# A change to a kernel

A Trainium2 kernel in Tile. Each change is traced through the code before it is run; then its result is given, and at the end why.

## The inputs

From the reference program:

~~~python
D_MODEL = 1024
BATCH = 1
SEQ = 512
DEPTH = 2
N_META = 16
POOL_WIDTH = D_MODEL // 2
POOL_WINDOWS = (2, 4, 8, 16)
POOL_GROUPS = len(POOL_WINDOWS)
POOL_GROUP_DIM = POOL_WIDTH // POOL_GROUPS
N_HEADS = 8
QK_NOPE_DIM = 64
QK_ROPE_DIM = 32
QK_HEAD_DIM = QK_NOPE_DIM + QK_ROPE_DIM
V_HEAD_DIM = 64
MLA_WIDTH = N_HEADS * V_HEAD_DIM
KV_LORA_RANK = 256
Q_LORA_RANK = 768
ROPE_THETA = 10000.0
NORM_EPS = 1e-6
Q_BLOCK = 128
MASK_VALUE = -1e30
IN_SPLITS = (POOL_WIDTH, POOL_WIDTH, Q_LORA_RANK, KV_LORA_RANK, QK_ROPE_DIM, MLA_WIDTH, D_MODEL, D_MODEL)
D_IN = sum(IN_SPLITS)
IN_SPLIT_POINTS = tuple(int(v) for v in np.cumsum(IN_SPLITS)[:-1])
DEPTH_2 = 1
N_ATTN_HEADS = 8
SUB_HEAD_DIM = 64
V_HEAD_DIM_2 = 2 * SUB_HEAD_DIM
ATTN_WIDTH = N_ATTN_HEADS * V_HEAD_DIM_2
LAMBDA_BASE = 0.8
LAMBDA_AMP = 0.6
LAMBDA_RATE = 0.3
LRU_WIDTH = 1024
LRU_BLOCKS = 8
LRU_BLOCK_DIM = LRU_WIDTH // LRU_BLOCKS
CONV_WIDTH = 4
CONV_PAD_LEFT = (CONV_WIDTH - 1) // 2
LRU_C = 8.0
def setup_inputs(seed=0):
    out = dict(first_inputs(seed))
    for name, value in second_inputs(seed + 1).items():
        if name != "x":
            out[name + "_2"] = value
    return out
def setup_inputs(seed=0):
    import zlib
    import numpy as np
    out = dict(_drawn_inputs(seed))
    spreads = {}
    factors = {'norm_gain': 3.384,
     'pool_scale': 7.432,
     'q_a_norm_gain': 8.0,
     'kv_a_norm_gain': 8.0,
     'q_norm_gain': 8.0,
     'k_norm_gain': 8.0,
     'b_gates_2': 47.126,
     'q_norm_gain_2': 24.272,
     'k_norm_gain_2': 12.934,
     'attn_subln_gain_2': 109.695,
     'lru_ba_2': 200.0,
     'lru_bi_2': 200.0,
     'norm2_gain_2': 9.779,
     'b_group_router_2': 34.634,
     'b_expert_router_2': 44.8,
     'norm1_gain_2': 3.254,
     'lambda_q1_2': 6.163,
     'lambda_k1_2': 5.797,
     'lambda_k2_2': 5.626,
     'conv_w_2': 27.728,
     'conv_b_2': 64.0,
     'lru_wa_2': 45.512,
     'lru_wi_2': 43.408,
     'lru_lambda_2': 41.824,
     'w_lru_o_2': 8.0}
    for name, (base, spread) in spreads.items():
        noise = np.random.default_rng([zlib.crc32(name.encode()), seed]).standard_normal(out[name].shape)
        drawn = base * np.exp(spread * noise) if base else spread * noise
        out[name] = __import__('jax').numpy.asarray(drawn.astype(out[name].dtype))
    for name, factor in factors.items():
        out[name] = (out[name] * factor).astype(out[name].dtype)
    return out
~~~

## The kernel

This version passes the check below. Parts that the changes do not touch are left out, as marked.

~~~python
import math
from contextlib import ExitStack, nullcontext
from functools import partial
from itertools import chain
import numpy as np
import concourse.bass as bass
import concourse.tile as tile
from concourse import mybir
F32 = mybir.dt.float32
F32R = mybir.dt.float32r
BF16 = mybir.dt.bfloat16
I32 = mybir.dt.int32
# ... lines 13 to 16 left out
P = 128
D = 1024
KD = D // P
SEQ = 512
META = 16
T = META + SEQ
DEPTH = 2
EPS = 1e-6
POOL_WINDOWS = (2, 4, 8, 16)
HEADS = 8
# ... lines 27 to 35 left out
NT = len(TOK)
FULL = [(0, T // 2), (T // 2, T // 2)]
REAL = [(META, SEQ)]
Q_TILES = [(True, 0), (False, 0), (False, 2), (True, 4), (False, 4), (False, 6)]
# ... lines 40 to 48 left out
class Weights:
# ... lines 50 to 62 left out
    def get(self, i):
        if i in self.split:
            return self.split.pop(i)
# ... lines 66 to 71 left out
class Later:
    def __init__(self, kb, name, n, width=T, dt=F32):
# ... lines 74 to 84 left out
class SquareSums:
    def __init__(self, kb, acc, o, toks, kt):
        self.kb, self.acc, self.o, self.toks, self.kt = kb, acc, o, toks, kt
        self.sum = kb.pair("sum", F32)[:, 0] if toks is TOK2 else kb.med.tile([P, T], F32, name="z", bufs=4)
        self.live = {0: self.sum}
    def tile(self, k):
        if k not in self.live:
            self.live[k] = self.kb.med.tile([P, T], F32, name="sq")
        return self.live[k]
    def done(self, k, off):
        sq = self.live.pop(k)
        self.off = off
        if k:
            self.kb.nc.gpsimd.tensor_tensor(self.sum[:, off:], self.sum[:, off:], sq[:, off:], op=ALU.add)
    def finish(self, acc=None):
        sq = self.sum[:, self.off:] if self.toks is TOK2 else self.sum
        if acc is not None:
            self.acc, self.kb.fresh = acc, True
        self.kb.col_sums(self.acc, self.o, sq, self.toks)
class Builder:
    def __init__(self, tc, A):
        self.tc, self.nc, self.A = tc, tc.nc, A
    def split(self, pool, src, F, th, tl, cap, urgent=True, hpool=None):
        nc = self.nc
        lo = nc.vector
        H = (hpool or pool).tile([P, cap], F32R, name=th)
        L = pool.tile([P, cap], F32R, name=tl)
        with self.tc.high_priority() if urgent else nullcontext():
            nc.scalar.copy(H[:, :F], src)
            lo.tensor_tensor(L[:, :F], src, H[:, :F].bitcast(F32), op=ALU.subtract)
# ... lines 115 to 139 left out
    def pool(self, name, bufs, space=None, side=None):
        kw = {}
        if space is not None:
            kw["space"] = space
        if side is not None:
            kw["side"] = side
        return self.tc.tile_pool(name=name, bufs=bufs, reuse_waits="tile", **kw)
    def pair(self, name, dt, shape=(P, 2, T)):
        return self.big.tile(list(shape), dt, name=f"{name}{self.uid()}", tag="A")
    def tiles(self, name, n, dt=F32):
        out = []
        for i in range(0, n, 2):
            t = self.pair(name, dt)
            out += [t[:, 0], t[:, 1]]
        return out[:n]
    def uid(self):
        self.n = getattr(self, "n", 0) + 1
        return self.n
    def banks(self, stack, name, *counts):
        return [stack.enter_context(self.pool(f"{name}{i}", n, bass.MemoryType.PSUM)) for i, n in enumerate(counts)]
    def psum(self):
        return self.ps.tile([P, 512], F32, name="mm")
    def fm_steps(self, w, kt, mts, xH, xL, cols, evac):
        per = max(1, 1024 // (kt * P))
        cur = None
        for m in range(mts):
            if m % per == 0:
                cur = w.get(m // per)
            wH, wL = [t.rearrange("p (m k c) -> p m k c", m=per, k=kt)[:, m % per] for t in cur]
            for c0, n in cols:
                ps = self.psum()
                for k in range(kt):
                    self.mm3(ps[:, :n], wH[:, k], wL[:, k], xH[k][:, c0:c0 + n], xL[k][:, c0:c0 + n],
                             k == 0, k == kt - 1)
                evac(m, ps[:, :n], c0, n)
            yield
    def fm(self, *a):
        for _ in self.fm_steps(*a):
            pass
    def bcast_cols(self, cols, tiles, out, name):
        nc = self.nc
        o = 0
        for lo in range(0, len(tiles), 4):
            grp = tiles[lo:lo + 4]
            ps = self.psum()
            q = 0
            for j, n in grp:
                nc.tensor.matmul(ps[:, q:q + n], cols[:n, j:j + 1].to_broadcast([n, P]), self.ident[:n, :n],
                                 start=True, stop=True)
                q += n
            nc.vector.tensor_copy(out[:, o:o + q], ps[:, :q])
            o += q
    def const(self):
        nc, cp, G = self.nc, self.cp, self.nc.gpsimd
        self.ident = cp.tile([P, P], F32, name="ident")
        self.ones = cp.tile([P, 2], F32, name="ones")
        jp = cp.tile([P, P], F32, name="jp")
# ... lines 197 to 210 stand in the diff
        self.ident_b = cp.tile([P, P], BF16, name="ident_b")
        G.tensor_copy(self.ident_b, self.ident)
        self.mask_b = cp.tile([P, P], BF16, name="mask_b")
        G.tensor_scalar(self.mask_b, jp, 0.0, NEG, op0=ALU.is_lt, op1=ALU.mult)
        self.mask_m = cp.tile([META, META], F32, name="mask_m")
        G.tensor_scalar(self.mask_m, jp[:META, :META], 0.0, NEG, op0=ALU.is_gt, op1=ALU.mult)
        self.rcnt = cp.tile([P, 16], F32, name="rcnt")
        nc.gpsimd.iota(self.rcnt, pattern=[[1, 16]], base=1, channel_multiplier=0, allow_small_or_imprecise_dtypes=True)
        nc.vector.reciprocal(self.rcnt, self.rcnt)
    def rope1_tables(self):
        nc, cp, A = self.nc, self.cp, self.A
        buf = self.pair("trig", F32).rearrange("p a b -> p (a b)")
        o = [0]
        def take(n, dt=F32):
            t = buf[:, o[0]:o[0] + n]
            o[0] += n
            return t if dt == F32 else t.bitcast(dt)
        def grid():
            return take(NT * 16).rearrange("p (j c) -> p j c", j=NT)
        pi = take(4, I32)
        nc.sync.dma_start(pi, A["positions"])
        pos = take(NT)
        nc.gpsimd.iota(pos[:, 0:1], pattern=[[0, 1]], base=0, channel_multiplier=1,
                       allow_small_or_imprecise_dtypes=True)
        nc.vector.tensor_copy(pos[:, 1:], pi)
        nc.vector.tensor_scalar(pos[:, 1:], pos[:, 1:], float(META), None, op0=ALU.add)
        inv = take(16)
        nc.sync.dma_start(inv, A["inv_freq"].partition_broadcast(P))
        ang, turns, r, ra, sin, cos = [grid() for _ in range(6)]
        for j in range(NT):
            nc.vector.tensor_scalar(ang[:, j], inv, pos[:, j:j + 1], None, op0=ALU.mult)
        magic = 1.5 * 2.0 ** 23
        nc.vector.tensor_scalar(turns, ang, 1.0 / (2 * math.pi), magic, op0=ALU.mult, op1=ALU.add)
        nc.vector.tensor_scalar(turns, turns, -magic, None, op0=ALU.add)
        rest = 2 * math.pi
        src = ang
        for i in range(4):
            if i < 3:
                e = math.floor(math.log2(rest)) - 9
                part = math.floor(rest / 2.0 ** e) * 2.0 ** e
            else:
                part = float(np.float32(rest))
            rest -= part
            nc.vector.scalar_tensor_tensor(r, turns, -part, src, op0=ALU.mult, op1=ALU.add)
            src = r
        lim = 3.1415925
        nc.vector.tensor_scalar(r, r, lim, -lim, op0=ALU.min, op1=ALU.max)
        nc.scalar.activation(sin, r, AF.Sin)
        nc.vector.tensor_scalar(ra, r, -1.0, None, op0=ALU.mult)
        nc.vector.tensor_tensor(ra, ra, r, op=ALU.min)
        nc.vector.tensor_scalar(ra, ra, math.pi / 2, None, op0=ALU.add)
        nc.scalar.activation(cos, ra, AF.Sin)
        self.TC, self.TS = {}, {}
        for l in range(DEPTH):
            g = self.sm.tile([P, ROPE], F32, name="g_k")
            nc.sync.dma_start(g, A["k_norm_gain"][l, 0, NOPE:].partition_broadcast(P))
            C = self.sm.tile([P, NT, ROPE], F32, name=f"TC{l}")
# ... lines 268 to 283 left out
        self.TQ = [self.sm.tile([P, T], F32, name=f"TQ{f}") for f in range(2)]
        def rows():
            for f in range(2):
                for j, (t0, n) in enumerate(TOK):
# ... lines 288 to 291 left out
    def prologue(self, gain, tiles, off, toks, tag):
        nc = self.nc
        V, S = nc.vector, nc.scalar
# ... lines 295 to 298 left out
        def split(k, x):
            S.activation(xH[k], x[:, off:], AF.Copy, scale=gain[:, k:k + 1])
            V.scalar_tensor_tensor(xL[k], x[:, off:], gain[:, k:k + 1], xH[k].bitcast(F32), op0=ALU.mult, op1=ALU.subtract)
# ... lines 302 to 305 left out
    def col_sums(self, acc, o, sq, toks):
        for j in sorted((j for j in range(len(toks)) if toks[j][1]), key=lambda j: -toks[j][1]):
            t0, n = toks[j]
            self.nc.tensor.matmul(acc[:n, o + j:o + j + 1], sq[:, t0:t0 + n], self.ones[:, 0:1],
                                  start=self.fresh, stop=True, skip_group_check=True)
            self.fresh = False
    def layer(self, l, pro, squares, w_ckv):
        nc, A, tc = self.nc, self.A, self.tc
        V, S, E = nc.vector, nc.scalar, nc.tensor
        big, med, sm = self.big, self.med, self.sm
        q_cols = FULL if l == 0 else REAL
        q0 = 0 if l == 0 else META
        q_tok = list(range(NT)) if l == 0 else list(range(1, NT))
        wi = {k: Weights(self, A["w_" + k][l], 1024, 2) for k in W1 if k not in ("k_rope", "c_kv")}
        xH, xL, acc, _, ssx = pro
        gqa = self.col("gqa", A["q_a_norm_gain"][l], KQ)
        gkva = self.col("gkva", A["kv_a_norm_gain"][l], KKV)
        psc = self.col("psc", A["pool_scale"][l], 4)
        gk = self.col("gk96", A["k_gain"][l], 1)
        gq = self.col("gq96", A["q_gain"][l], 1)
        V.tensor_tensor(gk, gk, gq, op=ALU.mult)
        def sums(o):
            sums_of[o].finish()
            s = sm.tile([P, NT], F32, name=f"cols{o}")
            V.memset(s[:, 0:1], 1.0)
            if o < 10 or l == 0:
                V.tensor_copy(s[:META, 0:1], acc[:META, o:o + 1])
            V.tensor_copy(s[:, 1:NT], acc[:, o + 1:o + NT])
            return s
        sums_of = {0: ssx}
        def ev_lat(dst, gain, o, kt, toks):
            ss = SquareSums(self, acc, o, toks, kt)
            sums_of[o] = ss
            def ev(m, ps, c0, n):
                sl = slice(c0, c0 + n)
                S.activation(ss.tile(m)[:, sl], ps, AF.Square)
                S.activation(dst[0][m][:, sl], ps, AF.Copy, scale=gain[:, m:m + 1])
                V.scalar_tensor_tensor(dst[1][m][:, sl], ps, gain[:, m:m + 1], dst[0][m][:, sl].bitcast(F32),
                                       op0=ALU.mult, op1=ALU.subtract)
                if c0 + n == T:
                    ss.done(m, 0 if toks[0][1] else META)
            return ev
        ckvH, ckvL = self.tiles("ckvH", KKV, F32R), self.tiles("ckvL", KKV, F32R)
        self.fm(w_ckv, KD, KKV, xH, xL, FULL, ev_lat((ckvH, ckvL), gkva, 5, KKV, TOK))
        for square in squares:
            square()
        cqH, cqL = self.tiles("cqH", KQ, F32R), self.tiles("cqL", KQ, F32R)
        qtoks = TOK if l == 0 else [(0, 0)] + TOK[1:]
        if l == 0:
            rope_rows = self.rope1_tables()
        steps = self.fm_steps(wi["c_q"], KD, KQ, xH, xL, q_cols, ev_lat((cqH, cqL), gqa, 10, KQ, qtoks))
        for _ in range(3):
            next(steps)
        sx = sums(0)
        vx = sm.tile([P, NT], F32, name="vx")
        V.tensor_scalar(vx, sx, 1.0 / D, EPS, op0=ALU.mult, op1=ALU.add)
        inv = sm.tile([P, NT], F32, name="inv")
        self.rsqrt(inv, vx, [P, NT], sm)
        epsx = sm.tile([P, NT], F32, name="epsx")
        V.tensor_scalar(epsx, vx, EPS, None, op0=ALU.mult)
        skv = sums(5)
        r2kv = sm.tile([P, NT], F32, name="r2kv")
        V.scalar_tensor_tensor(skv, skv, 1.0 / 256, epsx, op0=ALU.mult, op1=ALU.add)
        self.rsqrt(r2kv, skv, [P, NT], sm)
        for _ in steps:
# ... lines 371 to 379 stand in the diff
        w.load(0)
        src = w.raw[0][:, :KD * ROPE].rearrange("p (k c) -> p k c", k=KD)
        wkr = self.wp.tile([P, KD, 2, ROPE], F32R, name="wkr", tag="wh")
        S.copy(wkr[:, :, 0], src)
        V.tensor_tensor(wkr[:, :, 1], src, wkr[:, :, 0].bitcast(F32), op=ALU.subtract)
        wkr = wkr.rearrange("p k h c -> p k (h c)")
        kr = med.tile([2 * ROPE, T], F32, name="sq")
        for c0, n in FULL:
            ps = self.psum()
            for k in range(KD):
                for i, x in enumerate((xH, xL)):
                    E.matmul(ps[:2 * ROPE, :n], wkr[:, k], x[k][:, c0:c0 + n], start=k == i == 0,
                             stop=k == KD - 1 and i == 1)
            S.copy(kr[:, c0:c0 + n], ps[:2 * ROPE, :n])
        kpe = sm.tile([P, NT, ROPE], F32, name="kpe")
        V.memset(kpe[:, 0], 0.0)
        ps = self.psum()
        for j, (t0, n) in enumerate(TOK):
            E.matmul(ps[:n, j * ROPE:(j + 1) * ROPE], kr[:, t0:t0 + n], self.fold, start=True, stop=True)
        V.tensor_scalar(kpe[:META, 0], ps[:META, :ROPE], inv[:META, 0:1], None, op0=ALU.mult)
        V.tensor_tensor(kpe[:, 1:], ps[:, ROPE:NT * ROPE].rearrange("p (j c) -> p j c", c=ROPE),
                        inv[:, 1:, None].to_broadcast([P, NT - 1, ROPE]), op=ALU.mult)
        rot = sm.tile([P, NT, ROPE], F32, name="rot")
        tmp = sm.tile([P, NT, ROPE], F32, name="ropetmp")
        TCk, TSk = self.TC[l], self.TS[l]
        V.tensor_tensor(rot, kpe, TCk, op=ALU.mult)
        V.tensor_tensor(tmp[:, :, :16], kpe[:, :, 16:], TSk[:, :, :16], op=ALU.mult)
        V.tensor_tensor(tmp[:, :, 16:], kpe[:, :, :16], TSk[:, :, 16:], op=ALU.mult)
        V.tensor_tensor(rot, rot, tmp, op=ALU.add)
        tor = tmp
        nc.gpsimd.tensor_copy(tor[:, :, :16], rot[:, :, 16:])
        nc.gpsimd.tensor_copy(tor[:, :, 16:], rot[:, :, :16])
# ... lines 412 to 417 stand in the diff
            t = self.pair("vt", F32, (P, 2, SEQ))
            vt += [t[:, 0], t[:, 1]]
        wkv = Weights(self, A["w_kv_b"][l], 1024, 2)
        sk = sm.tile([P, NT, HEADS], F32, name="sk")
        V.memset(sk[:, 0], 1.0)
        for hf in range(2):
            wH, wL = [t.rearrange("p (k c) -> p k c", k=KKV) for t in wkv.get(hf)]
            hs = slice(4 * hf, 4 * hf + 4)
            for j, (t0, n) in enumerate(TOK):
                ps = self.psum()
                for k in range(KKV):
                    self.mm3(ps[:n], ckvH[k][:, t0:t0 + n], ckvL[k][:, t0:t0 + n], wH[:, k], wL[:, k],
                             k == 0, k == KKV - 1)
                p4 = ps[:n].rearrange("p (h c) -> p h c", h=4)
                S.activation(km[j][:n, hs, :NOPE], p4[:, :, :NOPE], AF.Copy, scale=r2kv[:n, j:j + 1])
                V.tensor_scalar(vt[j][:n, hf * 256:(hf + 1) * 256].rearrange("p (h c) -> p h c", h=4),
                                p4[:, :, NOPE:], r2kv[:n, j:j + 1], None, op0=ALU.mult)
                sqk = med.tile([P, 4, NOPE], F32, name="sqk", tag="pr")
                S.activation(sqk[:n], km[j][:n, hs, :NOPE], AF.Square)
                V.tensor_reduce(sk[:n, j, hs], sqk[:n], axis=AX.X, op=ALU.add)
        V.tensor_tensor(sk, sk, skr[:, :, None].to_broadcast([P, NT, HEADS]), op=ALU.add)
        V.tensor_scalar(sk, sk, 1.0 / QK, EPS, op0=ALU.mult, op1=ALU.add)
        r3k = sm.tile([P, NT, HEADS], F32, name="r3k")
        self.rsqrt(r3k, sk, [P, NT, HEADS], sm)
        for j, (t0, n) in enumerate(TOK):
            r3 = r3k[:n, j, :, None]
            V.tensor_tensor(km[j][:n, :, :NOPE], km[j][:n, :, :NOPE], r3.to_broadcast([n, HEADS, NOPE]), op=ALU.mult)
            for c, t in ((NOPE, rot), (QK, tor)):
                V.tensor_tensor(km[j][:n, :, c:c + ROPE], t[:n, j, None, :].to_broadcast([n, HEADS, ROPE]),
                                r3.to_broadcast([n, HEADS, ROPE]), op=ALU.mult)
        qT = [self.pair("qT", F32, (P, 2, T)) for _ in range(4)]
        live = {}
# ... lines 450 to 456 stand in the diff
                for i in range(4):
                    h = h0 + i
                    rows = slice(i * ROPE, (i + 1) * ROPE)
                    for f, r in enumerate((NOPE, QK)):
                        V.tensor_tensor(qT[h // 2][r:r + ROPE, h % 2, sl], ps[rows], self.TQ[f][rows, sl], op=ALU.mult)
            else:
# ... lines 463 to 481 stand in the diff
        def k_steps():
            for j in [*range(1, NT), 0]:
                t0, n = TOK[j]
                for h0 in (0, 4):
                    ps = self.psum()
                    for i in range(4):
                        E.transpose(ps[:, i * n:(i + 1) * n], km[j][:n, h0 + i, :], self.ident[:n, :n])
                    for i in (0, 2):
                        dst = kT[(h0 + i) // 2][:, :, t0:t0 + n]
                        src = ps[:, i * n:(i + 2) * n].rearrange("p (h t) -> p h t", h=2)
                        if i:
                            V.tensor_scalar(dst, src, gk, None, op0=ALU.mult)
                        else:
                            S.activation(dst, src, AF.Copy, scale=gk)
                yield
        u = self.tiles("u", 4)
        def ev_u(m, ps, c0, n):
            V.tensor_tensor(u[m][:, c0:c0 + n], ps, inv_b[:, c0:c0 + n], op=ALU.mult)
        def ev_silu2(dst):
            def ev(m, ps, c0, n):
                z = dst[m][:, c0:c0 + n]
                th = med.tile([P, T], F32, name="z", bufs=4)
                V.tensor_tensor(z, ps, inv_b[:, c0:c0 + n], op=ALU.mult)
                S.activation(th[:, :n], z, AF.Tanh, scale=0.5)
                V.scalar_tensor_tensor(z, th[:, :n], 1.0, z, op0=ALU.add, op1=ALU.mult)
            return ev
        szm = self.tiles("szm", 4)
        z_steps = self.fm_steps(wi["z_mla"], KD, 4, xH, xL, q_cols, ev_silu2(szm))
# ... lines 510 to 522 stand in the diff
            E.transpose(ps[:n, j * HEADS:(j + 1) * HEADS], qss[:, t0:t0 + n], self.ident[:HEADS, :HEADS])
        if l == 0:
            V.tensor_copy(sb[:META, 0], ps[:META, :HEADS])
        V.tensor_copy(sb[:, 1:], ps[:, HEADS:NT * HEADS].rearrange("p (j h) -> p j h", h=HEADS))
        r3q = sm.tile([P, NT, HEADS], F32, name="r3q")
# ... lines 528 to 534 stand in the diff
            zs = self.tiles("zs", 4)
            yield from self.fm_steps(wi["z_pool"], KD, 4, xH, xL, q_cols, ev_silu2(zs))
            G = nc.gpsimd
            def zt(dt=F32):
                return med.tile([P, T], dt, name="z", bufs=4)
            pp = self.pair("means", F32)
            def mix(g):
                w = POOL_WINDOWS[g]
                s, d, i = u[g], 1, 0
                while d < w:
                    s2 = pp[:, i]
                    i = 1 - i
                    G.tensor_copy(s2[:, :d], s[:, :d])
                    G.tensor_tensor(s2[:, d:], s[:, d:], s[:, :T - d], op=ALU.add)
                    s, d = s2, 2 * d
                x = pp[:, i]
                G.tensor_scalar(x[:, q0:], s[:, q0:], 1.0 / w, None, op0=ALU.mult)
                if l == 0:
                    G.tensor_tensor(x[:, :w - 1], s[:, :w - 1], self.rcnt[:, :w - 1], op=ALU.mult)
                G.tensor_tensor(u[g][:, q0:], x[:, q0:], u[g][:, q0:], op=ALU.subtract)
            def ev_gmla(m, ps, c0, n):
                sl = slice(c0, c0 + n)
                z = zt()
                V.tensor_tensor(z[:, :n], ps, inv_b[:, sl], op=ALU.mult)
                S.activation(gm[m][:, sl], z[:, :n], AF.Tanh, scale=0.5)
            for g in range(4):
                mix(g)
            gates = self.fm_steps(wi["g_mla"], KD, KD, xH, xL, q_cols, ev_gmla)
            wgH, wgL = Weights(self, A["pool_w_group"][l], 512, 1).get(0)
            wgH = wgH.rearrange("p (g c) -> p g c", g=4)
            wgL = wgL.rearrange("p (g c) -> p g c", g=4)
            for g in range(4):
                next(gates)
                yield
                mH, mL = zt(F32R), zt(F32R)
                S.copy(mH[:, q0:], u[g][:, q0:])
                V.tensor_tensor(mL[:, q0:], u[g][:, q0:], mH[:, q0:].bitcast(F32), op=ALU.subtract)
                next(gates)
                yield
                for c0, n in q_cols:
                    sl = slice(c0, c0 + n)
                    ps = self.psum()
                    self.mm3(ps[:, :n], wgH[:, g], wgL[:, g], mH[:, sl], mL[:, sl], True, True)
                    yp = zt()
                    V.scalar_tensor_tensor(yp[:, :n], ps[:, :n], psc[:, g:g + 1], zs[g][:, sl], op0=ALU.mult, op1=ALU.mult)
                    S.activation(ypH[g][:, sl], yp[:, :n], AF.Copy, scale=0.5)
                    V.scalar_tensor_tensor(ypL[g][:, sl], yp[:, :n], 0.5, ypH[g][:, sl].bitcast(F32),
                                           op0=ALU.mult, op1=ALU.subtract)
            def ev_copy(m, ps, c0, n):
                S.copy(part[m][:, c0:c0 + n], ps)
            yield from self.fm_steps(Weights(self, A["pool_w_up"][l], 1024, 2), 4, KD, [ypH[g] for g in range(4)],
                                     [ypL[g] for g in range(4)], q_cols, ev_copy)
            def ev_gpool(m, ps, c0, n):
                sl = slice(c0, c0 + n)
                z = zt()
                V.tensor_tensor(z[:, :n], ps, inv_b[:, sl], op=ALU.mult)
                S.activation(z[:, :n], z[:, :n], AF.Tanh, scale=0.5)
                V.scalar_tensor_tensor(part[m][:, sl], z[:, :n], 1.0, part[m][:, sl], op0=ALU.add, op1=ALU.mult)
            yield from self.fm_steps(wi["g_pool"], KD, KD, xH, xL, q_cols, ev_gpool)
        part, gm, og = Later(self, "part", KD), Later(self, "gm", KD), []
        ypH, ypL = Later(self, "ypH", 4, T, F32R), Later(self, "ypL", 4, T, F32R)
        fill = fillers()
        for step, _ in enumerate(self.attention1(l, qT, kT, vt, r3q, szm, og), 1):
            for _ in range(1 if step % 4 == 2 else 2):
                next(fill, None)
        for _ in fill:
            pass
        mgH, mgL = self.tiles("mgH", KD, F32R), self.tiles("mgL", KD, F32R)
        def ev_merge(m, ps, c0, n):
            sl = slice(c0, c0 + n)
            z = med.tile([P, T], F32, name="z", bufs=4)
# ... lines 606 to 608 left out
            V.scalar_tensor_tensor(mgL[m][:, sl], z[:, :n], 0.5, mgH[m][:, sl].bitcast(F32),
                                   op0=ALU.mult, op1=ALU.subtract)
# ... lines 611 to 613 left out
    def attention1(self, l, qT, kT, vt, r3q, szm, og):
        nc = self.nc
        V, S, E = nc.vector, nc.scalar, nc.tensor
        med, sm = self.med, self.sm
        om = []
        def meta():
            n = META
            ps = self.ps_tr.tile([P, 512], F32, name="tr")
            for h in range(HEADS):
                E.matmul(ps[:n, h * n:(h + 1) * n], qT[h // 2][:, h % 2, :n], kT[h // 2][:, h % 2, :n], start=True, stop=True)
            s = sm.tile([n, HEADS, n], F32, name="ms")
            V.tensor_tensor(s, ps[:n, :HEADS * n].rearrange("p (h c) -> p h c", h=HEADS),
                            r3q[:n, 0, :, None].to_broadcast([n, HEADS, n]), op=ALU.mult)
            V.tensor_tensor(s, s, self.mask_m[:, None, :].to_broadcast([n, HEADS, n]), op=ALU.add)
            mx = sm.tile([n, HEADS], F32, name="mmx")
            V.tensor_reduce(mx, s, axis=AX.X, op=ALU.max)
            V.tensor_tensor(s, s, mx[:, :, None].to_broadcast([n, HEADS, n]), op=ALU.subtract)
# ... lines 631 to 633 left out
            V.tensor_tensor(s, s, mx[:, :, None].to_broadcast([n, HEADS, n]), op=ALU.mult)
            pt = self.ps_tr.tile([P, 512], F32, name="tr")
            for h in range(HEADS):
                E.transpose(pt[:n, h * n:(h + 1) * n], s[:, h, :], self.ident[:n, :n])
            sT = sm.tile([n, HEADS * n], F32, name="msT")
            S.copy(sT, pt[:n, :HEADS * n])
            op = self.ps_tr.tile([P, 512], F32, name="tr")
            for h in range(HEADS):
                c = (h // 2) * n
                r = VD * (h % 2)
                E.matmul(op[r:r + VD, c:c + n], vt[0][:n, h * VD:(h + 1) * VD], sT[:, h * n:(h + 1) * n],
                         start=True, stop=True)
            o = sm.tile([P, HEADS // 2 * n], F32, name="om")
            S.copy(o, op[:, :HEADS // 2 * n])
# ... lines 648 to 653 left out
        for hp in range(HEADS // 2):
            po = self.ps_pv.tile([P, 512], F32, name="pv")
            for i in range(1, NT):
# ... lines 657 to 660 left out
                parts = list(zip(cuts, cuts[1:]))
                pr = med.tile([P, T, 2], F32, name="pr")
# ... lines 663 to 666 left out
                for e in range(2):
                    c = r3q[:, i, 2 * hp + e:2 * hp + e + 1]
                    scs = []
                    for q, (a, b) in enumerate(parts):
                        sc = self.ps_sc.tile([P, 512], F32, name="sc")
                        scs.append(sc[:, :b - a])
                        E.matmul(sc[:, :b - a], qT[hp][:, e, t0:t0 + n], kT[hp][:, e, a:b], start=True, stop=b < nk)
                        if b == nk:
                            E.matmul(sc[:, t0 - a:nk - a], self.mask_b, self.ident_b, start=False, stop=True)
# ... lines 676 to 679 left out
                    for q, (a, b) in enumerate(parts):
# ... lines 681 to 688 left out
                E.transpose(ptm[:2 * META, :n], pr[:, :META].rearrange("p k e -> p (k e)"), self.ident)
# ... lines 690 to 693 left out
                for lo in range(0, len(blocks), 4):
                    grp = blocks[lo:lo + 4]
                    pt = self.ps_tr.tile([P, 512], F32, name="tr")
                    for q, (e, b) in enumerate(grp):
                        E.transpose(pt[:, q * P:(q + 1) * P], pr[:, META + b * P:META + (b + 1) * P, e], self.ident)
                    pT = med.tile([P, 512], F32, name="pT", bufs=3)
                    cp = S.copy if lo == 0 else V.tensor_copy
                    cp(pT[:, :len(grp) * P], pt[:, :len(grp) * P])
                    for q, (e, b) in enumerate(grp):
                        pts[e, b] = pT[:, q * P:(q + 1) * P]
                pi = po[:, (i - 1) * P:i * P]
                E.matmul(pi, pm, vm[:, hp], start=True, stop=False, skip_group_check=True)
                for e in range(2):
# ... lines 707 to 709 left out
                    for b in range(nb):
                        E.matmul(dst, pts[e, b], vt[1 + b][:, hc], start=False, stop=b == nb - 1,
# ... lines 712 to 715 left out
                E.transpose(pi, ok.rearrange("p e c -> p (e c)"), self.ident)
# ... lines 717 to 724 left out
            self.gate_og(dst, po, szm[hp], slice(META, T))
            yield
    def gate_og(self, dst, o, sz, sl):
# ... lines 728 to 732 left out
        nc.vector.scalar_tensor_tensor(dst[:, 1, sl], g[:, :n], 0.5, dst[:, 0, sl].bitcast(F32),
                                       op0=ALU.mult, op1=ALU.subtract)
    def wout(self, w, mgH, mgL, cols, res, spill, add):
        nc = self.nc
        live = {}
        def ev(m, ps, c0, n):
            sl = slice(c0, c0 + n)
            if m not in live:
                live[m] = self.med.tile([P, 2, T], F32, name="xr", tag="pr")
                nc.sync.dma_start(live[m][:, 0, cols[0][0]:], res[m][:, cols[0][0]:])
            r, x = live[m][:, 0], live[m][:, 1]
            nc.vector.tensor_tensor(x[:, sl], ps, r[:, sl], op=ALU.add)
            if c0 + n == T:
# ... lines 746 to 749 left out
    def block1(self):
        nc, tc, A = self.nc, self.tc, self.A
        with ExitStack() as ctx:
# ... lines 753 to 770 left out
            for k in range(KD):
                split(k, x[k])
                if k >= 4:
                    early.pop(0)()
            while len(early) > 2:
                early.pop(0)()
# ... lines 777 to 797 left out
    def block2(self, xH, xL, squares, out):
        nc, A, tc = self.nc, self.A, self.tc
        V, S, E = nc.vector, nc.scalar, nc.tensor
        with ExitStack() as ctx:
# ... lines 802 to 812 left out
            epsx = sm.tile([P, 4], F32, name="epsx2")
# ... lines 814 to 857 left out
            next(steps)
            acc = self.ps_pv.tile([P, SEQ], F32, name="pv")
            squares.finish(acc)
            V.tensor_scalar(vx, acc[:, :4], 1.0 / D, EPS, op0=ALU.mult, op1=ALU.add)
            self.rsqrt(inv, vx, [P, 4], sm)
            next(steps)
            self.bcast_cols(inv, [(j, P) for j in range(4)], inv_b, "inv2")
            V.tensor_scalar(epsx, vx, EPS, None, op0=ALU.mult)
# ... lines 866 to 868 left out
            for _ in steps:
                pass
# ... lines 871 to 873 left out
            def ev_gelu2(m, ps, c0, n):
# ... lines 875 to 883 left out
                V.scalar_tensor_tensor(lL[m], z, 0.5, lH[m].bitcast(F32), op0=ALU.mult, op1=ALU.subtract)
            qkv = [{}, {}]
            gelu = self.fm_steps(wi["lru_g"], KD, 8, xH, xL, C0, ev_gelu2)
            fill = chain(self.qkv2(0, wi, xH, xL, inv, epsx, qkv[0]), gelu)
            wl = Weights(self, A["w2_lru"], 1024, 1)
            for grp in range(4):
                wH, wL = [t.rearrange("p (n m c) -> p n m c", n=2, m=4) for t in wl.get(grp)]
                units = []
                for nn in range(2):
                    n = 2 * grp + nn
                    rH = med.tile([P, SEQ], F32R, name="rH", tag="hl")
                    rL = med.tile([P, SEQ], F32R, name="rL", tag="hl")
                    ix = med.tile([P, 2, SEQ], F32, name="ix", tag="pr")
                    a, m2 = self.pair("la", F32, (P, 2, SEQ)), self.pair("lm", F32, (P, 2, SEQ))
                    S.copy(rH, xr[n])
                    V.tensor_tensor(rL, xr[n], rH.bitcast(F32), op=ALU.subtract)
                    for dd in range(2):
                        u = 8 * dd + n
                        if dd == 0:
                            pr, pi = [self.ps_sc.tile([P, SEQ], F32, name="sc") for _ in range(2)]
# ... lines 904 to 927 left out
                for _ in range(5 if grp < 2 else 4):
                    next(fill, None)
# ... lines 930 to 932 left out
            def ev_lru_o(m, ps, c0, n):
                S.copy(part[m], ps)
# ... lines 935 to 947 left out
            fill = chain(gelu,
                         self.fm_steps(Weights(self, A["w_lru_o_2"], 1024, 2), KD, 8, lH, lL, C0, ev_lru_o),
                         self.qkv2(1, wi, xH, xL, inv, epsx, qkv[1]))
            for step, _ in enumerate(self.attention2(0, qkv[0], ld, gs, o)):
                for _ in range(2 if step >= 2 else 0):
                    next(fill, None)
            for _ in fill:
                pass
# ... lines 956 to 959 left out
            for step, _ in enumerate(self.attention2(1, qkv[1], ld, gs, o)):
                if step >= 0:
                    next(fill, None)
            for _ in fill:
                pass
        self.route = self.keep.enter_context(self.pool("route", 1))
        with ExitStack() as ctx:
# ... lines 967 to 979 left out
            def ev_merge(m, ps, c0, n):
# ... lines 981 to 984 left out
                V.scalar_tensor_tensor(mL[m], z, 0.5, mH[m].bitcast(F32), op0=ALU.mult, op1=ALU.subtract)
# ... lines 986 to 1002 left out
            def rows(m, xo):
                sl = slice(m * P, m * P + P)
                pt = self.ps_tr.tile([P, 512], F32, name="tr")
                for j, (t0, w) in enumerate(TOK2):
                    E.transpose(pt[:, j * P:(j + 1) * P], xo[:, t0:t0 + w], self.ident)
                xr = med.tile([P, 4, P], F32, name="xrow")
                hr = med.tile([P, 4, P], F32, name="hr")
                S.copy(xr, pt.rearrange("p (j c) -> p j c", j=4))
# ... lines 1011 to 1013 left out
            def ev_out(m, ps, c0, n):
# ... lines 1015 to 1018 left out
                sq = ssum if m == 0 else med.tile([P, SEQ], F32, name="sq3", tag="z", bufs=3)
                S.activation(sq, xo, AF.Square)
                if 0 < m < KD - 1:
                    nc.gpsimd.tensor_tensor(ssum, ssum, sq, op=ALU.add)
                def square_sums(src):
                    for j, (t0, w) in enumerate(TOK2):
                        E.matmul(acc[:, 80 + j:81 + j], src[:, t0:t0 + w], self.ones[:, 0:1], start=False,
                                 stop=src is sq, skip_group_check=True)
                def logits():
                    for j, (t0, w) in enumerate(TOK2):
                        E.matmul(acc[:, 20 * j:20 * j + 20], xo[:, t0:t0 + w], wr[:, m], start=m == 0 and j == 0,
# ... lines 1030 to 1033 left out
                if m:
                    held.pop()()
# ... lines 1036 to 1038 left out
                else:
                    square_sums(ssum)
                    logits()
                    square_sums(sq)
# ... lines 1043 to 1048 left out
    def lambda2(self):
# ... lines 1050 to 1058 left out
        nc.vector.tensor_tensor(neg, s[:, 1:2], s[:, 0:1], op=ALU.subtract)
# ... lines 1060 to 1076 left out
    def qkv2(self, b, wi, xH, xL, inv, epsx, out):
        nc = self.nc
        V, S = nc.vector, nc.scalar
        sm, med = self.sm, self.med
        if b == 0:
            self.rope2_tables()
        for w in ("k", "q", "v"):
# ... lines 1084 to 1088 left out
            pss = [self.psum() for _ in range(4)]
# ... lines 1090 to 1100 left out
            for j in range(4):
# ... lines 1102 to 1105 left out
                sq = med.tile([P, SEQ], F32, name="sq_", tag="th")
# ... lines 1107 to 1109 left out
                S.activation(sq, ps, AF.Square)
                V.tensor_reduce(ss[:, j], sq.rearrange("p (s c) -> p s c", s=8), axis=AX.X, op=ALU.add)
# ... lines 1112 to 1121 left out
            V.scalar_tensor_tensor(ss, ss, 1.0 / 64, epsx[:, :, None].to_broadcast([P, 4, 8]), op0=ALU.mult, op1=ALU.add)
# ... lines 1123 to 1131 left out
    def attention2(self, b, qkv, lneg, gs, out):
        nc = self.nc
        V, S, E = nc.vector, nc.scalar, nc.tensor
        sm, med = self.sm, self.med
        qt, kt, vt, rq = qkv["q"], qkv["k"], qkv["v"], qkv["f"]
        halves = (slice(0, 64), slice(64, P)), (slice(64, P), slice(0, 64))
        for hh in range(4):
            h = 4 * b + hh
            KH = self.pair("kh2", F32R, (P, 2, SEQ))
            KL = med.tile([P, SEQ], F32R, name="kl2", tag="hl")
            QS = self.pair("q2", F32R, (P, 2, SEQ))
            for src, t2 in ((kt, KH), (qt, QS)):
                pt = self.ps_tr.tile([P, SEQ], F32, name="tr")
                for j in range(4):
                    E.transpose(pt[:, j * P:(j + 1) * P], src[j][:, hh * P:(hh + 1) * P], self.ident)
                for c, (own, other) in enumerate(halves):
                    S.copy(t2[own, c], pt[own])
                    low = KL[own] if t2 is KH else t2[other, c]
                    V.tensor_tensor(low, pt[own], t2[own, c].bitcast(F32), op=ALU.subtract)
# ... lines 1151 to 1155 left out
            for i in range(4):
# ... lines 1157 to 1162 left out
                cc = rq[:, i, 2 * hh:2 * hh + 2]
                for c, (own, _) in enumerate(halves):
                    c1 = slice(c, c + 1)
                    sc = self.ps_sc.tile([P, SEQ], F32, name="sc")
                    E.matmul(sc, QS[:, c, ts], KH[:, c], start=True, stop=False)
                    E.matmul(sc, QS[own, c, ts], KL[own], start=False, stop=True)
# ... lines 1169 to 1175 left out
                for j in range(4):
                    E.transpose(pt[:, j * P:(j + 1) * P], pr[:, 0, j * P:(j + 1) * P], self.ident)
                pT = med.tile([P, SEQ], F32, name="pT", bufs=2)
                S.copy(pT, pt)
                for j in range(4):
                    E.matmul(po[:, i], pT[:, j * P:(j + 1) * P], vt[j][:, hh * P:(hh + 1) * P], start=j == 0, stop=j == 3)
# ... lines 1182 to 1186 left out
            V.tensor_scalar(so, so, 1.0 / P, EPS, op0=ALU.mult, op1=ALU.add)
            self.rsqrt(so, so, [P, 4], sm)
            V.tensor_tensor(ot, ot, so[:, :, None].to_broadcast([P, 4, P]), op=ALU.mult)
            for j in range(4):
                E.transpose(po[:, j], ot[:, j], self.ident)
# ... lines 1192 to 1194 left out
            V.scalar_tensor_tensor(t2[:, 1], po, gs, t2[:, 0].bitcast(F32), op0=ALU.mult, op1=ALU.subtract)
            yield
    def expert_weights(self, i, pool=None, queue=None):
        if pool is None:
            w = self.big.tile([P, 2 * T], F32, name=f"we{self.uid()}", tag="A")
# ... lines 1200 to 1203 left out
    def routing_constants(self):
        nc, A, sm = self.nc, self.A, self.route
        V, G = nc.vector, nc.gpsimd
        kw = dict(allow_small_or_imprecise_dtypes=True)
        R = {}
        def tile(name, shape, dt=F32):
            R[name] = sm.tile(list(shape), dt, name=name)
            return R[name]
        nc.sync.dma_start(tile("br", [P, 20]), A["b_router"].partition_broadcast(P))
        G.iota(tile("iota", [P, P]), pattern=[[1, P]], base=1, channel_multiplier=0, **kw)
        V.tensor_copy(tile("iota_b", [P, P], BF16), R["iota"])
        V.memset(tile("eps", [P, 1]), EPS)
        jp = tile("before", [P, P])
        G.iota(jp, pattern=[[1, P]], base=0, channel_multiplier=-1, **kw)
        V.tensor_scalar(tile("upto_b", [P, P], BF16), jp, 0.0, None, op0=ALU.is_ge)
        V.memset(tile("allone_b", [P, P], BF16), 1.0)
        G.iota(tile("first", [P, 4]), pattern=[[-1, 4]], base=4, channel_multiplier=0, **kw)
        G.iota(tile("spare", [P, 1]), pattern=[[0, 1]], base=SEQ, channel_multiplier=1, **kw)
        t = tile("tok", [P, 4, 3])
        G.iota(t[:, :, 0], pattern=[[0, 4]], base=0, channel_multiplier=1, **kw)
        G.iota(t[:, :, 1], pattern=[[P, 4]], base=0, channel_multiplier=0, **kw)
# ... lines 1225 to 1227 left out
        G.iota(t[:, :, 0], pattern=[[-1, EG], [1, EG]], base=0, channel_multiplier=0, **kw)
        G.iota(t[:, :, 1], pattern=[[1, EG], [-1, EG]], base=0, channel_multiplier=0, **kw)
        V.tensor_scalar(t, t, 0.0, None, op0=ALU.is_gt)
        t = tile("tab", [P, NE, 20])
        G.iota(t[:, :, 4:], pattern=[[-1, NE], [1, NE]], base=0, channel_multiplier=0, **kw)
        V.tensor_scalar(t[:, :, 4:], t[:, :, 4:], 0.0, None, op0=ALU.is_equal)
        return R
    def routing(self, acc, R):
        nc, A = self.nc, self.A
        V, S, E = nc.vector, nc.scalar, nc.tensor
# ... lines 1238 to 1252 left out
        V.tensor_reduce(gmx, gl, axis=AX.X, op=ALU.max)
        V.tensor_tensor(goh, gl, b4(gmx), op=ALU.is_ge)
        V.tensor_tensor(goh, goh, R["first"][:, None, :].to_broadcast([P, 4, 4]), op=ALU.mult)
        V.tensor_reduce(top, goh, axis=AX.X, op=ALU.max)
        V.tensor_tensor(goh, goh, b4(top), op=ALU.is_equal)
# ... lines 1258 to 1262 left out
        for h, op in enumerate((ALU.is_gt, ALU.is_ge)):
# ... lines 1264 to 1274 left out
        V.tensor_scalar(chosen, place, 1.5, None, op0=ALU.is_lt)
        V.tensor_tensor(ec_b.rearrange("p j (g e) -> p j g e", g=NG), spread(chosen), gb, op=ALU.mult)
        ps = self.psum()
        E.matmul(ps[:, :4 * NE], R["upto_b"], ec_b.rearrange("p j e -> p (j e)"), start=True, stop=False,
                 skip_group_check=True)
        for j in range(4):
            E.matmul(ps[:, (j + 1) * NE:5 * NE], R["allone_b"], ec_b[:, j:j + 1].to_broadcast([P, 4 - j, NE]),
# ... lines 1282 to 1288 left out
        V.tensor_tensor(ge, gl, b4(gmx), op=ALU.subtract)
        S.activation(ge, ge, AF.Exp)
        V.tensor_reduce(gw, ge, axis=AX.X, op=ALU.add)
        m1, m2, o2 = sv("m1", 4), sv("m2", 4), sv("o2", 4, 4)
        V.tensor_reduce(m1, es, axis=AX.X, op=ALU.max)
        V.scalar_tensor_tensor(o2, place, 1.0, es, op0=ALU.is_equal, op1=ALU.mult)
        V.tensor_reduce(m2, o2, axis=AX.X, op=ALU.add)
        c1, c2 = sv("c1", 4), sv("c2", 4)
        V.tensor_tensor(c2, m2, m1, op=ALU.subtract)
        S.activation(c2, c2, AF.Exp)
        V.tensor_scalar(c1, c2, 1.0, None, op0=ALU.add)
        V.tensor_tensor(c1, c1, gw, op=ALU.mult)
        V.reciprocal(c1, c1)
        V.tensor_tensor(c1, c1, inv, op=ALU.mult)
        V.tensor_tensor(c2, c2, c1, op=ALU.mult)
        fac, w1 = sv("fac", 4, HX), sv("w1", 4, EG)
        V.tensor_copy(fac[:, :, 0], inv)
        V.scalar_tensor_tensor(w1, place, 0.0, b4(c1), op0=ALU.is_equal, op1=ALU.mult)
        V.scalar_tensor_tensor(o2, place, 1.0, b4(c2), op0=ALU.is_equal, op1=ALU.mult)
        V.tensor_tensor(w1, w1, o2, op=ALU.add)
# ... lines 1309 to 1311 left out
        for q in range(3):
            part = R["tok_b"][:, :, 3 + q * HX:3 + (q + 1) * HX]
            V.tensor_copy(part, fac)
            if q < 2:
                V.tensor_tensor(fac, fac, part, op=ALU.subtract)
# ... lines 1317 to 1323 left out
    def slots(self, rank, n, name, pool, now=True):
        V, E, R = self.nc.vector, self.nc.tensor, self.R
# ... lines 1326 to 1332 left out
        def products(j, a, b):
            for e in range(n):
                E.matmul(pd[:, W * e + a:W * e + b], ohs[j][:, e], R["tok_b"][:, j, a:b],
# ... lines 1336 to 1358 left out
    def moe(self, out):
        nc, A, tc = self.nc, self.A, self.tc
        V, S, E, G = nc.vector, nc.scalar, nc.tensor, nc.gpsimd
        with ExitStack() as ctx:
# ... lines 1363 to 1368 left out
            def gather(s):
                xe = med.tile([P, D], F32, name="xe", bufs=2)
                G.indirect_dma_start(out=xe, out_offset=None, in_=self.hbuf,
                                     in_offset=bass.IndirectOffsetOnAxis(ap=s[0], axis=0))
                return xe
            def feature_major(xe):
                eH = med.tile([P, KD, P], F32R, name="eH")
                eL = med.tile([P, KD, P], F32R, name="eL")
                for q in range(2):
                    pt = self.ps_tr.tile([P, 512], F32, name="tr")
                    for k in range(4):
                        E.transpose(pt[:, k * P:(k + 1) * P], xe[:, (4 * q + k) * P:(4 * q + k + 1) * P], self.ident)
                    p4 = pt.rearrange("p (k c) -> p k c", k=4)
                    ks = slice(4 * q, 4 * q + 4)
                    S.copy(eH[:, ks], p4)
                    V.tensor_tensor(eL[:, ks], p4, eH[:, ks].bitcast(F32), op=ALU.subtract)
# ... lines 1385 to 1399 left out
            def hidden(hd, pu, last=False):
                V.tensor_tensor(hd, hd, pu, op=ALU.mult)
                pt = self.ps_tr.tile([P, 512], F32, name="tr")
                for k in range(4):
                    E.transpose(pt[:, k * P:(k + 1) * P], hd[:, k * P:(k + 1) * P], self.ident)
# ... lines 1405 to 1407 left out
                S.copy(hH, p4)
                V.tensor_tensor(hL, p4, hH.bitcast(F32), op=ALU.subtract)
                return hH, hL
            def down(s, h, weights, cw, between=None, last=False):
# ... lines 1412 to 1425 left out
                G.indirect_dma_start(out=out, out_offset=bass.IndirectOffsetOnAxis(ap=s[1], axis=0),
# ... lines 1427 to 1432 left out
            def static_weights(e):
                def get(i):
                    at = uses.index((e, i))
                    for e1, i1 in uses[len(parts):at + 1 + 1]:
                        w = self.ahead.pop((e1, i1), None)
# ... lines 1438 to 1471 left out
            with tc.If(most > P):
                nc.sync.dma_start(self.tab, self.R["tab"].rearrange("p e c -> p (e c)"))
                with tc.For_i(0, NE, 1) as e:
                    d = med.tile([P, 20], F32, name="d")
                    nc.sync.dma_start(d, self.tab[:, bass.ds(e * 20, 20)])
                    def loop_weights(i):
                        w = self.big.tile([P, 2 * T], F32, name="wl_", tag="A")
# ... lines 1479 to 1493 left out
    def build(self, out):
        nc, tc = self.nc, self.tc
        with ExitStack() as ctx, ExitStack() as late:
            en = ctx.enter_context
            self.keep = ctx
            self.cp = en(self.pool("cp", 1))
# ... lines 1500 to 1503 left out
            self.xs = [dr.tile([KD, P, T], F32, name=f"xs{i}") for i in range(DEPTH)]
# ... lines 1505 to 1529 left out
Q_COLS = np.concatenate([np.arange(h * QK + NOPE, h * QK + QK) if rope else np.arange(h * QK, h * QK + NOPE)
                         for rope, h0 in Q_TILES for h in range(h0, h0 + (4 if rope else 2))])
# ... lines 1532 to 1539 left out
def layout(i):
    A = {}
    A["xT"] = np.ascontiguousarray(np.concatenate([i["meta_tokens"], i["x"][0]], 0).T.reshape(KD, P, T))
    A["positions"] = np.ascontiguousarray(i["positions"].reshape(SEQ // P, P).T)
# ... lines 1544 to 1597 left out
~~~

## The check

Each version is built for the chip and then run in the instruction-level simulator with its race detector on. The run must end, and the outputs must be finite and agree with the reference within bounds. A version can fail by a data race, a semaphore race, a deadlock, NaN or inf, wrong values, a read of memory that it has not written, or a refusal by the build. The simulator fills memory that was never written with NaN and refuses most reads of bytes that still belong to an earlier tile. Tile gives a tile its slot at its first write; tiles of one tag take their slots in the order in which the code first writes them, while other ready work may be reordered; a deadlock over slots is found when the kernel is built. The race detector takes semaphore waits and drains, with what follows from them, as order. Queue order serves between TensorE's matmuls and transposes, except in the row-tile case below; on another engine it does not order a compute instruction's write after an earlier compute instruction's read, whatever the distance. It also counts as data races, when nothing orders them, two engines on one PSUM bank and 32-partition quadrant, reads included; two matmuls from different row tiles of one tiling mode into one bank and quadrant; and two Pool instructions in which different Q7 cores both read or both write the same 16 partitions, the cores being counted from each operand's start partition. A wait on an engine's compute instruction covers its earlier compute instructions. Most reads of SBUF or PSUM bytes last written under another tensor's name are refused, padding included.

## Change 1, to the kernel above

~~~diff
--- before.py
+++ after.py
@@ -197,14 +197,14 @@
         nc.gpsimd.iota(jp, pattern=[[1, P]], base=0, channel_multiplier=-1, allow_small_or_imprecise_dtypes=True)
         G.tensor_scalar(self.ident, jp, 0.0, None, op0=ALU.is_equal)
         nc.vector.memset(self.ones, 1.0)
-        self.heads = cp.tile([P, len(Q_TILES), HEADS], F32R, name="heads")
-        hh, lo = [cp.tile([P, len(Q_TILES), HEADS], F32, name=n) for n in ("hh", "hl")]
+        self.heads = cp.tile([P, len(Q_TILES), HEADS], F32, name="heads")
+        hh, lo = self.heads, cp.tile([P, len(Q_TILES), HEADS], F32, name="hl")
         for m, (rope, h) in enumerate(Q_TILES):
             G.iota(hh[:, m], pattern=[[NOPE, HEADS]], base=-NOPE * h, channel_multiplier=-2 if rope else -1,
                    allow_small_or_imprecise_dtypes=True)
         G.tensor_scalar(lo, hh, float(-NOPE), None, op0=ALU.is_gt)
         G.tensor_scalar(hh, hh, 0.0, None, op0=ALU.is_le)
-        G.tensor_tensor(self.heads, hh, lo, op=ALU.mult)
+        G.tensor_tensor(hh, hh, lo, op=ALU.mult)
         self.fold = cp.tile([2 * ROPE, ROPE], F32, name="fold")
         for p in (0, ROPE):
             G.tensor_copy(self.fold[p:p + ROPE], self.ident[p:p + ROPE, p:p + ROPE])
@@ -371,9 +371,6 @@
             pass
         if l == 0:
             rope_rows()
-        eq = sums(10)
-        V.scalar_tensor_tensor(eq, eq, 1.0 / 768, epsx, op0=ALU.mult, op1=ALU.add)
-        V.tensor_scalar(eq, eq, EPS, None, op0=ALU.mult)
         inv_b = med.tile([P, T], F32, name="inv_b", bufs=1)
         self.bcast_cols(inv, [(j, TOK[j][1]) for j in range(NT)], inv_b, "inv")
         w = Weights(self, A["w_k_rope"][l], 256, 1)
@@ -412,6 +409,9 @@
         V.tensor_tensor(kpe, kpe, kpe, op=ALU.mult)
         skr = sm.tile([P, NT], F32, name="skr")
         V.tensor_reduce(skr, kpe, axis=AX.X, op=ALU.add)
+        eq = sums(10)
+        V.scalar_tensor_tensor(eq, eq, 1.0 / 768, epsx, op0=ALU.mult, op1=ALU.add)
+        V.tensor_scalar(eq, eq, EPS, None, op0=ALU.mult)
         km = [self.pair("km", F32, (P, HEADS, P)) for _ in range(NT)]
         vt = []
         for j in range(0, NT, 2):
@@ -450,7 +450,7 @@
         def ev_q(m, ps, c0, n):
             sl = slice(c0, c0 + n)
             if m not in live:
-                live[m] = med.tile([P, T], F32, name="sq")
+                live[m] = med.tile([P, T], F32, name="z", bufs=4)
             S.activation(live[m][:, sl], ps, AF.Square)
             rope, h0 = Q_TILES[m]
             if rope:
@@ -463,19 +463,12 @@
                 for e in range(2):
                     S.copy(qT[h0 // 2][:NOPE, e, sl], ps[e * NOPE:(e + 1) * NOPE])
             if c0 + n == T:
-                sq = live.pop(m)[:, q0:]
-                hl = [med.tile([P, T], F32R, name="z", bufs=4)[:, q0:] for w in "HL"]
-                S.copy(hl[0], sq)
-                nc.gpsimd.tensor_tensor(hl[1], sq, hl[0].bitcast(F32), op=ALU.subtract)
                 if m:
                     q_sums(m - 1)
-                live["hl", m] = hl
         def q_sums(m):
-            hl = live.pop(("hl", m))
+            sq = live.pop(m)
             for c, (a, w) in enumerate(q_cols):
-                for i, t in enumerate(hl):
-                    E.matmul(qs[c][:HEADS, :w], self.heads[:, m], t[:, a - q0:a - q0 + w],
-                             start=m == 0 and i == 0, stop=m == len(Q_TILES) - 1 and i == 1)
+                E.matmul(qs[c][:HEADS, :w], self.heads[:, m], sq[:, a:a + w], start=m == 0, stop=m == len(Q_TILES) - 1)
         qs = [self.ps_sc.tile([P, 512], F32, name="sc") for _ in q_cols]
         self.fm(Weights(self, A["w_q_b"][l], 768, 2), KQ, len(Q_TILES), cqH, cqL, q_cols, ev_q)
         kT = [self.pair("kT", F32, (P, 2, T)) for _ in range(4)]
@@ -510,13 +503,14 @@
         k_steps = k_steps()
         next(k_steps)
         next(z_steps)
+        q_sums(len(Q_TILES) - 1)
         next(k_steps)
-        q_sums(len(Q_TILES) - 1)
         sb = sm.tile([P, NT, HEADS], F32, name="sb")
         V.memset(sb[:, 0], 1.0)
         qss = med.tile([HEADS, T], F32, name="sq")
         for c, (a, m) in enumerate(q_cols):
             S.copy(qss[:, a:a + m], qs[c][:HEADS, :m])
+        next(z_steps)
         ps = self.psum()
         for j in q_tok:
             t0, n = TOK[j]
@@ -528,7 +522,9 @@
         V.scalar_tensor_tensor(sb, sb, 1.0 / QK, eq[:, :, None].to_broadcast([P, NT, HEADS]), op0=ALU.mult, op1=ALU.add)
         self.rsqrt(r3q, sb, [P, NT, HEADS], sm)
         V.tensor_scalar(r3q, r3q, SCALE1, None, op0=ALU.mult)
-        for _ in zip(z_steps, k_steps):
+        for _ in zip(k_steps, z_steps):
+            pass
+        for _ in k_steps:
             pass
         def fillers():
             yield from self.fm_steps(wi["u_pool"], KD, 4, xH, xL, FULL, ev_u)
~~~

### Trace

1. Hunks in order.
 - const: `self.heads` becomes F32 and is its own scratch (`hh = self.heads`). The separate `hh` tile goes, and the final product is in place.
 - First block removed: `eq = sums(10)` with its two vector instructions leaves its place before `inv_b`.
 - Second block: the same three lines return after `skr`. They touch PSUM tile `acc`, the tag "z" sum tile, and sm tile `cols10`.
 - ev_q: `live[m]` moves from tag "sq" to tag "z", bufs=4.
 - ev_q tail and q_sums: the high/low split goes, and one F32 matmul per column range reads `sq[:, a:a + w]` into `qs[c]`.
 - `q_sums(5)` now stands before the second `next(k_steps)`, and one `next(z_steps)` is added after the `qss` copies.
 - The zip is reversed and a drain loop over `k_steps` is added.

2. Heads mask. Pool writes `hh[:, m]` for m = 0..5, reads all of it into `lo`, overwrites `hh` with `is_le`, then does `hh = hh * lo`. Does the overwrite destroy a value still needed? `lo` is computed from the iota values before `is_le` replaces them, and the last line needs only the 0/1 forms. For m = 0 (rope, h0 = 0) the value is 64c - 2p; the mask is 1 where -64 < 64c - 2p <= 0, so 32 partitions per head, as `ROPE` rows require. For m = 1 it is 64c - p, 64 partitions per head. The numbers match the old product.
 Can the Pool cores mix? Every operand starts at partition 0 and spans 128, so core k touches only its own 16 partitions. The overlapping accesses are between tile accesses whose dependencies Tile tracks. The buffer is named heads from its first write on. All operands are SBUF, legal for Pool.

3. Types and shape of the new matmul: stationary `self.heads[:, m]` is [128, 8] F32 and moving `sq` is [128, w] F32, both from SBUF, w = 264 for layer 0 and 512 for layer 1. The Trainium skill's TensorE page allows 512 moving columns for all dtypes, and 512 fp32 values fill exactly one 2 KiB bank. Both operands are plain F32, so no F32R pairing arises. Precision does not fall, since the unsplit F32 square replaces its high/low split.

4. Column indices. The old code sliced at q0 and used `a - q0`. The new code slices the whole tile at `a`. Layer 0: (0,264) and (264,264), both written by `S.activation(live[m][:, sl], ps, AF.Square)`. Layer 1: (16,512), written 16:528 and read 16:528. Is an unwritten column read? Columns 0:16 in layer 1 are never written and never read, so this closes.

5. Accumulation flags. Each `qs[c]` receives m = 0 with start, m = 1..4 with neither flag, m = 5 with stop. Calls: at the end of m = 1, q_sums(0); at m = 2, q_sums(1); at m = 3, q_sums(2); at m = 4, q_sums(3); at m = 5, q_sums(4); later q_sums(5). `if m:` skips only m = 0. The skill's PSUM page says `first_mm` clears its bank and quadrant only. The two `qs` tiles are separate PSUM tiles, hence separate banks, so the start on c = 1 does not disturb c = 0.
 Dictionary keys: `live.pop(m)` takes the key written as `live[m]`. At m = 5, live holds 4 and 5. After q_sums(4) it holds 5, and q_sums(5) finds it.

6. Moved `sums(10)`. Does any line between the two places read `eq`? The lines through `skr` use `inv`, `kr`, `kpe`, `rot`, `tmp` and `skr`; none reads `eq`. First use is in `scalar_tensor_tensor(sb, ..., eq[:, :, None]...)`, later. Does something overwrite its sources? `epsx` is not written again in the layer's printed code. The sum tile is tag "z", and between the places no printed line writes a new "z" tile. `acc` receives nothing else there, because the key-rope and fold matmuls go to `self.psum()` tiles.
 `self.fresh` is already False after sums(0), so the column matmuls carry start=False on columns 10..14. Those columns' bits are clear from that first start, unless an earlier matmul named them, and the sums at o = 0 and 5 name 0..4 and 5..9. The move does not alter this sequence. In layer 1 `qtoks` has (0,0), skipped by `if toks[j][1]`. Column 0 of `eq` comes from the memset of 1.0.

7. Slots of tag "z", 4 of them. Could the longer life of the c_q sum tile close a cycle? Its last reader is the `sums(10)` matmul group, issued before any ev_q line. Then order of first writes in layer 0 is q0..q5, th(0,0), th(0,1), th(1,0), th(1,1).
 - q4 needs one earlier tile free; q_sums(0), placed in m = 1, has freed q0 by then.
 - q5 can use q1, whose q_sums(1) is at m = 2.
 - th(0,0) and th(0,1) can use q2 and q3, freed at m = 3 and m = 4.
 - th(1,0) comes after q_sums(5) in code, so q4 and q5 are both releasable, along with the earlier th tiles.
 No release depends on a later matmul. In layer 1 one th per step makes it lighter.

8. Tag "sq" loses the six live tiles. It now holds `kr`, then `qss`. `kr` is last read by the fold matmuls, before `qss` is written, so the wait of `qss` is for earlier work. `qss` layer 1 columns 16:528 are written and `q_tok` reads only j = 1..4, starting at 16. Its source `qs` is complete, because q_sums(5) precedes the copies.

9. Iteration counts. z_steps yields 4 times. k_steps yields 5 times, for j = 1, 2, 3, 4, 0. Before the zip: k twice, z twice. Zip trips: k(3rd) z(3rd); k(4th) z(4th); k(5th), then z ends. Is the fifth k step lost? Its body runs before z is asked, with the transposes of j = 0 issued. The drain loop then only ends the generator. All five kT blocks and all four szm tiles are written.
 Against the old sequence z2 k3 z3 k4 z4 k5, the overall order k z k z k z k z k is the same. So the first writes in tag "A" and the weight fetches keep their relative order; only the r3q work sits one z step later. The second z step now precedes `ps = self.psum()`, so no "mm" tile is held open across it.

10. Other engines around q_sums(5): it reads `live[5]`, written by ScalarE, a dependency Tile orders. Its write to `qs` is followed by ScalarE copies on the same tiles, also tracked. Space shrinks: the removed tile is 6*8*4 = 192 bytes per partition, and "z" was already a [P, T] tag.

11. Weighing. The riskiest new access is the six square tiles in the four-slot "z" tag beside the held c_q sum. It closes on `q_sums(m - 1)` releasing each tile one step later and on `sums(10)` preceding ev_q. The omitted lines of Weights and the pool sizes leave a small remainder. No fault follows from the printed lines, so the forecast is that the version passes.

Verdict before the run: it passes the check (chance of passing: 91 in 100).

### Result

The version passed the check. It also gave the right result on a Trainium2 chip.

## Why change 1 passed

A near version read memory that it had not written, or went out of bounds:

~~~text
RuntimeError: Attempt to read data for sbuf tensor kT36_1443 (id: 164) accessed memory that's potentially conflicting with
  - trigq22_368 (line 148, 
~~~

From that version to this one:

~~~diff
--- before.py
+++ after.py
@@ -523,5 +523,7 @@
         self.rsqrt(r3q, sb, [P, NT, HEADS], sm)
         V.tensor_scalar(r3q, r3q, SCALE1, None, op0=ALU.mult)
-        for _ in zip(z_steps, k_steps):
+        for _ in zip(k_steps, z_steps):
+            pass
+        for _ in k_steps:
             pass
         def fillers():
~~~

Most fragile are the trip counts. `z_steps` yields 4 times, `k_steps` 5, since it runs `for j in [*range(1, NT), 0]`. The change adds a second `next(z_steps)` before the final loop, so 2 z steps and 3 k steps remain. With `zip(k_steps, z_steps)` the trips are k3 z3, k4 z4, then k5, whose body runs before z is found empty. All of kT is written; `for _ in k_steps` then only ends the generator.

The near version keeps the added `next(z_steps)` but has `zip(z_steps, k_steps)`: z3 k3, z4 k4, then z is asked first, is empty, and k5 never runs. That step is j = 0, so `kT[(h0 + i) // 2][:, :, t0:t0 + n]` for the 16 meta columns stays unwritten. The message names kT36_1443 against trigq22_368. kT comes from `pair`, tag "A". The name trigq22 has the form that `pair` gives, but no printed line makes a tile of that name, so that it shares tag "A" is inferred. The read met bytes of that earlier tile. Likely readers are `meta()` or the score matmuls; the printed part of the message does not say. The kernel before the change was safe with z first, because 3 z steps and 3 k steps remained.

The deciding rule is Python's `zip`, which stops at the first exhausted argument in order (code), plus the check's refusal of a read of another tile's bytes (message).

The trace in hindsight. The forecast was right. Step 9 decided it: it counted 4 against 5 yields and asked "Is the fifth k step lost?", closing on k being asked first. Its order k z k z k z k z k recounts correctly. Step 8 is false in "It now holds `kr`, then `qss`": `SquareSums.tile` also draws tag "sq" tiles (`name="sq"`) for the latent squares; they are read before `kr` is written or by tracked Pool adds, so nothing follows. Step 11 ranked the "z" slots as riskiest, while the near run shows the loop order was. The pass settles the doubt about slots in "z"; the left-out Weights lines and pool sizes raised no failure.

To carry over. When a change advances one of two generators that a `zip` later drains together, recount the remaining steps of each and check which is asked first, since the other's last step may never run and leave part of a tile unwritten.
